# A change to a kernel

A Trainium2 kernel in raw Bass. Each change is traced through the code before it is run; then its result is given, and at the end why.

## The inputs

From the reference program:

~~~python
D_MODEL = 1024
BATCH = 1
SEQ = 256
DEPTH = 2
CTX_LEN = 256
GRID_W = 64
MLA_HEADS = 8
MLA_NOPE = 64
MLA_ROPE = 32
MLA_V = 64
MLA_QK = MLA_NOPE + MLA_ROPE
Q_LORA = 768
KV_LORA = 256
NA_HEADS = 8
NA_DIM = 64
NA_KH = 8
NA_KW = 16
D_FF = 4 * D_MODEL
N_BRANCH = 2
ROPE_BASE = 10000.0
ROPE_PAIRS = MLA_ROPE // 4
EPS = 1e-6
Q_BLOCK = 128
OFF_CQ = N_BRANCH * D_MODEL
OFF_CKV = OFF_CQ + Q_LORA
OFF_KR = OFF_CKV + KV_LORA
OFF_NA = OFF_KR + MLA_ROPE
IN_COLS = OFF_NA + 3 * NA_HEADS * NA_DIM
N_MIXERS = 4
F32 = jnp.float32
ML_HEADS = 4
ML_DK = 256
ML_DV = 512
ML_QK = ML_HEADS * ML_DK
ML_INNER = ML_HEADS * ML_DV
ML_CHUNK = 64
ML_SPLITS = (ML_QK, 2 * ML_QK, 2 * ML_QK + ML_INNER, 2 * ML_QK + 2 * ML_INNER, 2 * ML_QK + 3 * ML_INNER)
ML_PROJ = 2 * ML_QK + 3 * ML_INNER + 4 * ML_HEADS
AT_HEADS = 16
AT_KV_HEADS = 4
AT_GROUP = AT_HEADS // AT_KV_HEADS
AT_HEAD_DIM = 64
AT_WINDOW = 128
AT_BLOCK = 128
AT_Q = AT_HEADS * AT_HEAD_DIM
AT_KV = AT_KV_HEADS * AT_HEAD_DIM
def setup_inputs(seed=0):
    out = dict(first_inputs(seed))
    for name, value in second_inputs(seed + 1).items():
        if name != "x":
            out[name + "_2"] = value
    return out
def setup_inputs(seed=0):
    import zlib
    import numpy as np
    out = dict(_drawn_inputs(seed))
    spreads = {}
    factors = {'g_attn': 3.339,
     'g_qa': 8.0,
     'g_kva': 3.419,
     'g_mla_q': 8.0,
     'g_mla_k': 8.0,
     'g_na_q': 8.0,
     'g_na_k': 8.0,
     'rpb': 8.0,
     'ctx_2': 3.052,
     'ada_b_2': 8.0,
     'norm_g_2': 8.0,
     'ml_head_g_2': 8.0,
     'at_q_g_2': 8.0,
     'at_k_g_2': 8.0,
     'at_sink_2': 8.0}
    for name, (base, spread) in spreads.items():
        noise = np.random.default_rng([zlib.crc32(name.encode()), seed]).standard_normal(out[name].shape)
        drawn = base * np.exp(spread * noise) if base else spread * noise
        out[name] = __import__('jax').numpy.asarray(drawn.astype(out[name].dtype))
    for name, factor in factors.items():
        out[name] = (out[name] * factor).astype(out[name].dtype)
    return out
~~~

## The kernel

This version passes the check below. Parts that the changes do not touch are left out, as marked.

~~~python
from contextlib import ExitStack
import numpy as np
import concourse.bass as bass
from concourse import mybir
F32 = mybir.dt.float32
BF16 = mybir.dt.bfloat16
F32R = mybir.dt.float32r
ALU = mybir.AluOpType
ACT = mybir.ActivationFunctionType
AX = mybir.AxisListType
D = 1024
CTX = 256
# ... lines 13 to 56 left out
    out = np.full((2, 2, 128, 4, 6, GRID_W), NEG, np.float32)
    for q in range(128):
        r, c = q // GRID_W, q % GRID_W
        j0 = min(max(c - NA_KW // 2, 0), GRID_W - NA_KW)
        at = slice(j0 - c + NA_KW - 1, j0 - c + 2 * NA_KW - 1)
        out[:, :, q, :, :, j0:j0 + NA_KW] = rpb[:, :, 5 - r:11 - r, at].reshape(2, 2, 4, 6, NA_KW)
    return out.reshape(2, 2, 128, 4 * 6 * GRID_W)
def zones():
    i = np.arange(128)
    z, x = np.zeros((128, 128)), np.full((128, 128), NEG)
    mf = np.where(i[None, :] <= i[:, None], 0.0, NEG)
    mb = np.where(i[None, :] >= i[:, None], 0.0, NEG)
    return np.concatenate([z, z, z, mf, x, z, z, x, mb, z, z, mb, z], 1).astype(np.float32)
ADA = ([("b", l, v, a) for l in range(2) for v in range(6) for a in range(4)]
       + [("s", l, v, a) for l in range(2) for v in range(3) for a in range(4)])
VECTORS = [ADA[4 * r][:3] for r in range(18)]
MLP_ORDER = [(1, 0), (1, 1), (2, 0), (1, 2), (2, 1), (1, 3), (2, 2), (2, 3)]
AT_START = 8
MLP_PANELS = [(f"ff{kind}", 0, 4 * g + a) for kind, g in MLP_ORDER for a in range(4)]
GATES = [(kind, 0, h) for h in range(4) for kind in ("gm", "gn", "mo")]
AFTER = (GATES + [("wo", 0, 3)] * 2 + MLP_PANELS[3:29] + MLP_PANELS[-2:-1] + MLP_PANELS[-1:] * 3
         + [("no", 1, 3)] + [("wo", 1, 3)] * 7 + [("mq", a) for a in range(2, 4)] + [("mv", 0)] + [("mk", a) for a in range(3)] + [("mo", a) for a in range(2, 8)])
WITH = {key: [AT_START + n for n, x in enumerate(AFTER) if x == key] for key in AFTER}
TURN = WITH[("wo", 1, 3)]
SIDE_AT = {(kind, 1, h): TURN[2 * h - 2 + n] for h in range(1, 4) for n, kind in enumerate(("mo", "no"))}
LATENT_ONLY = [("b", 1, v) for v in range(2, 6)] + [("s", 1, 2)]
LSTM_UNITS = [(h, tile) for h in range(4) for tile in range(4)]
LSTM_VALUES = ([(h, a, tile) for h in range(3) for a in range(2) for tile in range(4) if h or a]
               + [(3, 0, 0), (3, 0, 1), (3, 1, 0), (3, 1, 1), (3, 0, 2), (3, 0, 3), (3, 1, 2), (3, 1, 3)])
LSTM_PIECES = [1, 1, 1, 3, 3, 1, 1, 3, 3, 1, 1, 3, 1, 1, 2, 1, 0, 0, 0]
SUMMED = {AT_START + n for n, key in enumerate(AFTER) if key in MLP_PANELS[3:29] or len(key) == 2 or key in GATES}
SIDE = {("as", k): k % 4 for k in range(8)} | {("ada", i): 4 + n for n, i in enumerate(SIDE_AT.values())}
# ... lines 89 to 96 stand in the diff
        return 8
    if (kind == "ukv" or kind in ("mo", "no") and len(key) == 3 and l == 0 or kind == "wo" and l == 0 and n < 3
            or kind == "ff2" and l == 0 and n < 15 or kind == "mw" and n < 7):
        return 8
    if kind in ("cq", "ckv", "gm", "gn", "ff1") and l == 1 or kind == "ff1" and n < 2 or kind == "mq" and n < 2 or kind == "atz":
        return 120
    return 0
WCOLS = 2304
POOL_PANELS = [("uq", 0, 0), ("uq", 1, 0)]
class Panel:
    def __init__(self, key, src, nk, n, i):
        self.key, self.src, self.nk, self.n, self.i = key, src, nk, n, i
        self.whole = key[0] in ("ada", "as") or key == ("kr", 0, 0)
        self.buf = self.before = self.slot = self.last = None
        self.turn = 0
        self.side = SIDE.get(key)
        self.first = 0 if self.whole else first_column(key)
    def split(self, pair):
        return pair[self.buf][:, self.first:self.first + self.nk * self.n]
    def view(self, t):
        return t[:, 0:self.nk * self.n].rearrange("p (k n) -> p k n", n=self.n)
    def half(self, t, a):
        h = self.nk * self.n // 2
        return t[:, a * h:a * h + h]
    def on_pool(self):
        return self.key in POOL_PANELS
def plan():
    items, late = [], []
    def panel(key, w, k0, nk, n0, n):
        items.append(Panel(key, (*w, k0, n0), nk, n, len(items)))
        while key[0] != "ada" and late:
# ... lines 128 to 139 left out
    def cols(key, w, k0, nk, n0, n1, first=0):
        for a, at in enumerate(range(n0, n1, 256)):
# ... lines 142 to 146 left out
        kind, l, v, q = ADA[i]
# ... lines 148 to 177 left out
        for kind, g in MLP_ORDER:
# ... lines 179 to 225 left out
    def up(self, signal, *names):
        signal.n += 1
        self.mark(signal, *names)
        return signal.sem, 1
# ... lines 230 to 244 left out
        self.psum, self.done, self.of, self.turn, self.held = psum, done, {}, 0, set()
# ... lines 246 to 267 left out
def program(nc, d, out):
    with ExitStack() as ctx:
        uid = [0]
        def name(s):
            uid[0] += 1
            return f"{s}_{uid[0]}"
# ... lines 274 to 277 left out
        pe, ve, se, po = (Signal(sem(n)) for n in ("tensor_done", "vector_done", "scalar_done", "pool_done"))
        done = Done()
        up, mark = done.up, done.mark
        s_const, s_small, s_out = sem("consts_in"), sem("small_in"), sem("out_stored")
        s_x = {"ctx": sem("ctx_in"), "lat": sem("x_in"), "ctx2": sem("ctx2_in")}
        s_raw = [sem("panel_in") for _ in range(NRAW + SIDES)]
        s_zone, s_kept = sem("zones_in"), sem("x_kept")
        s_gates, s_rows = sem("gates_kept"), sem("gate_rows_in")
        s_bias = [sem("bias_in") for _ in range(2)]
# ... lines 287 to 291 left out
        with ExitStack() as st:
            xF = [sb([128, 8, T], F32, st) for _ in range(2)]
        XAh, XAl = sb([128, 8, T], F32R), sb([128, 8, T], F32R)
        raw = [sb([128, PCOLS]) for _ in range(NRAW)]
        whi = [sb([128, WCOLS], F32R) for _ in range(2)]
        wlo = [sb([128, WCOLS], F32R) for _ in range(2)]
        sc = {n: sb([128, 8, 32]) for n in "bs"}
        mod = {("b", l): sb([128, 6, 8, 2]) for l in range(2)} | {("s", l): sb([128, 3, 8, 2]) for l in range(2)}
        arow = [sb([128, 256]) for _ in range(2)]
        parts_of = [sb([128, 1024]) for _ in range(2)]
# ... lines 302 to 304 left out
        work = sb([128, 4, T])
        utmp, utmp2 = [work[:, 0], work[:, 1]], [work[:, 2], work[:, 3]]
# ... lines 307 to 310 left out
        with ExitStack() as mix:
# ... lines 312 to 315 left out
            with ExitStack() as st:
                raw += [sb([128, 2048], F32, st) for _ in range(4)]
# ... lines 318 to 321 left out
            with ExitStack() as st:
# ... lines 323 to 340 left out
                mPT = [sb([128, 2, 512], F32, st) for _ in range(2)]
                mst = [sb([128, 64], F32, st) for _ in range(3)]
                bias = [sb([128, 4, 6, 64], F32, st),
# ... lines 344 to 347 left out
            with ExitStack() as st:
                yF = [sb([128, 8, T], F32, st) for _ in range(2)]
# ... lines 350 to 352 left out
        with ExitStack() as st:
            H = [(sb([128, 8, T], F32R, st), sb([128, 8, T], F32R, st)) for _ in range(2)]
        zone = sb([128, NZONES])
        with ExitStack() as mix:
            hnT = sb([128, 16, T], F32, mix)
            with ExitStack() as st:
                lqT, lkT = sb([128, 8, T], F32, st), sb([128, 8, T], F32, st)
                WT = [sb([128, T], F32, st) for _ in range(2)]
                lg = sb([128, 4, 2, 2, 4], F32, st)
                lf, la, lb = (sb([128, 4, 2, 4], F32, st) for _ in range(3))
# ... lines 363 to 366 left out
                tri = [sb([128, 128], F32, st) for _ in range(2)]
                pre = sb([128, 2, 4, 4], F32, st)
            with ExitStack() as st:
                lYh, lYl = sb([128, 8, T], F32R, st), sb([128, 8, T], F32R, st)
                s1 = [sb([128, T], F32, st) for _ in range(4)]
        with ExitStack() as mix:
# ... lines 373 to 376 left out
            with ExitStack() as st:
# ... lines 378 to 383 left out
                asums, arms, ascr = (sb([128, 2, 16], F32, st) for _ in range(3))
                atabs = sb([128, 2, 4, 2, 32], F32, st)
                nsink = sb([128, 16], F32, st)
                aPT = [sb([128, 2, 512], F32, st) for _ in range(2)]
                marks = sb([128, 3, 128], BF16, st)
                ast = [sb([128, 32], F32, st) for _ in range(3)]
# ... lines 390 to 411 left out
        def head_units(l, kind, qT, kT, vt, base, y, bias_of=None, rms=None):
            units = []
            for q0 in (CTX,) if l else (CTX, 0) if kind == "M" else (0, CTX):
                for p in range(4):
                    at_ = [base(2 * p + g) for g in range(2)]
                    for xs in ((0,), (1,)) if q0 else ((0, 1),):
                        r = slice(q0 + xs[0] * 128, q0 + xs[-1] * 128 + 128)
                        tiles = slice(q0 // 128 + xs[0], q0 // 128 + xs[-1] + 1)
                        units.append(dict(
# ... lines 421 to 424 left out
                            bias=[bias_of(2 * p + g, xs[0]) for g in range(2)] if bias_of and q0 else None,
# ... lines 426 to 433 left out
        def na_units(l):
            return head_units(l, "N", nT["q"], nT["k"], nvt, lambda h: (slice(64 * (h % 2), 64 * (h % 2) + 64), h // 2), (Nh, Nl),
                              lambda h, x: bias[h // 4][:, h % 4, 2 - 2 * x:6 - 2 * x, :].rearrange("p i j -> p (i j)"))
        def at_units():
            halves = [slice(0, 64), slice(64, 128)]
            return [dict(n=4, xs=1, q=[[aqT[pr, p, x * 128:x * 128 + 128]] for pr in halves], k=[akT[pr, p // 2, :] for pr in halves],
                         v=lambda k, g, p=p: vd[:, k, p // 2], bias=None,
# ... lines 441 to 466 left out
        def sync(e):
            e.dma_start(xT[:, :, 0:CTX], d["ctxT"]).then_inc(s_x["ctx"], 16)
            e.dma_start(xT[:, :, CTX:T], d["xT"]).then_inc(s_x["lat"], 16)
            for p in items:
# ... lines 471 to 478 left out
                if p.key == ("cq", 1, 2):
                    e.wait_ge(*done(("x", "n1.1", 7, "l")))
# ... lines 481 to 489 left out
        def tensor(e):
# ... lines 491 to 518 left out
            def key_groups(p):
# ... lines 520 to 522 left out
                for k in range(8):
                    for n, x in ((2 * k, XAh), (2 * k + 1, XAl)):
# ... lines 525 to 543 left out
            def weight_pair(keys, p, xs, parts, s, amid=None):
                c0 = PARTS[parts[0]][0]
                o = [bank(key) for key in keys]
                hi, lo = p.view(p.split(whi)), p.view(p.split(wlo))
                for x in parts:
                    a, b, _ = PARTS[x]
                    for k in range(p.nk):
# ... lines 551 to 554 left out
                        e.wait_ge(*done(("xlo", s, k, x)))
# ... lines 556 to 563 left out
            def weight_four(keys, pair, xs, s, amid=None, parts="cl"):
                c0 = PARTS[parts[0]][0]
                o = [bank(key)[:, 0:T - c0] for key in keys]
                for x in parts:
                    a, b, _ = PARTS[x]
                    for k in range(8):
# ... lines 570 to 577 left out
                        e.wait_ge(*done(("xlo", s, k, x)))
# ... lines 579 to 602 left out
            def tokens_left(key, p, n0, n1, xs, tile, ready=None, among=range(6)):
                o = bank(key, among)[:, 0:n1 - n0]
                hi, lo = p.view(p.split(whi)), p.view(p.split(wlo))
                r = slice(tile * 128, tile * 128 + 128)
                for k in range(p.nk):
# ... lines 608 to 611 left out
                    e.matmul(o, xh[:, r], hi[:, k, n0:n1], start=k == 0, stop=False)
                    e.matmul(o, xh[:, r], lo[:, k, n0:n1], start=False, stop=False)
                    t = e.matmul(o, xl[:, r], hi[:, k, n0:n1], start=False, stop=k == p.nk - 1)
# ... lines 615 to 627 left out
            def xa(k):
                return XAh[:, k, :], XAl[:, k, :]
# ... lines 630 to 636 left out
            def ada(i):
                p = at["ada", i]
                kind, _, _, q = ADA[i]
# ... lines 640 to 669 left out
            def rms(s, x):
                a, b, _ = PARTS[x]
# ... lines 672 to 675 left out
            def turn(s, p, key, xs, parts, c0, amid=(0, 5), vectors=4):
# ... lines 677 to 679 left out
                for x in parts:
                    a, b, _ = PARTS[x]
# ... lines 682 to 685 left out
            def softmax(s, units, PT, beside=None):
                n_u = len(units)
                for i in range(n_u + 3):
# ... lines 689 to 706 left out
                    if 2 <= i < n_u + 2:
# ... lines 708 to 712 left out
                        for g in range(2):
                            for k in range(n):
                                for x in range(xs):
                                    c = (4 * g + k * xs + x) * 64
                                    for hf in range(2):
                                        r = slice(64 * hf, 64 * hf + 64)
                                        t = e.transpose(o[hf][:, c:c + 64],
                                                        work[r, 2 * par + g, (x * n + k) * 128:(x * n + k) * 128 + 128], ident[r, r])
# ... lines 721 to 734 left out
            def first_sums(x):
                a, b, _ = PARTS[x]
                key = ("rms", "n1.0", x)
# ... lines 738 to 760 left out
            def first_features():
                keys = [("cq", 0, c) for c in range(6)]
                o = [bank(key) for key in keys]
                for k in range(8):
                    p = at["cq", 0, k // 2]
                    hi, lo = p.view(p.split(whi)), p.view(p.split(wlo))
                    for x in ("c", "l") if k == 0 else ("cl",):
                        a, b = PARTS[x[0]][0], PARTS[x[-1]][1]
                        e.wait_ge(*done(("lo", p.i, k % 2)))
                        for y in x:
                            e.wait_ge(*done(("xlo", "n1.0", k, y)))
                        for c in range(6):
                            w = slice(c * 128, c * 128 + 128)
                            e.matmul(o[c][:, a:b], hi[:, k % 2, w], XAh[:, k, a:b], start=x == "c", stop=False)
                            e.matmul(o[c][:, a:b], hi[:, k % 2, w], XAl[:, k, a:b], start=False, stop=False)
                            t = e.matmul(o[c][:, a:b], lo[:, k % 2, w], XAh[:, k, a:b], start=False, stop=k == 7)
# ... lines 777 to 785 left out
            def first_layer(l):
# ... lines 787 to 789 left out
                s = f"n1.{l}"
# ... lines 791 to 808 left out
                def latent_sums():
# ... lines 810 to 812 left out
                    for x in range(2):
                        for tile in range(4) if x else tiles:
                            c = tile * 128 - (0 if x else q0)
                            t = e.matmul(o[:, 4 * x + tile:4 * x + tile + 1], work[:, 2 + x, c:c + 128], ones[:, 0:1], start=True, stop=True)
# ... lines 817 to 920 left out
                s, parts = f"n2.{l}", "l" if last else "cl"
# ... lines 922 to 931 left out
                if last:
# ... lines 933 to 936 left out
                    mark(pe, ("xa free", "s0", "c"))
                n = 0
                for kind, g in MLP_ORDER:
                    hh, hl = H[g % 2]
                    for a in range(4):
                        p = at[f"ff{kind}", l, 4 * g + a]
                        if kind == 2 and g == 3 and a == 3:
                            turn("s0" if last else "n1.1", p, ("ff2", l, g), lambda k: (hh[:, k, :], hl[:, k, :]), parts, q0, (0, 6))
# ... lines 945 to 966 left out
                        if last and n == EARLY:
                            rms("s0", "c")
# ... lines 969 to 971 left out
            def lstm_layer():
                s = "s0"
# ... lines 974 to 1023 left out
                for i in range(19):
# ... lines 1025 to 1034 left out
                    left = LSTM_PIECES[i]
                    if left:
                        project()
                        left -= 1
                    if i in ahead:
                        output_gate(*ahead[i])
                    if 1 <= i < 17:
# ... lines 1042 to 1044 left out
                        x0 = work[:, 2 * ((i - 1) % 2), 0:n]
# ... lines 1046 to 1048 left out
                    for _ in range(left):
# ... lines 1050 to 1067 left out
                for g in range(2):
# ... lines 1069 to 1082 left out
                    for a in range(4):
                        p = at["mw", 4 * g + a]
                        if g == 1 and a == 3:
                            turn("s1", p, ("mw", g), lambda k: (lYh[:, k, :], lYl[:, k, :]), "cl", 0)
# ... lines 1087 to 1095 left out
            def attention_layer():
                s = "s1"
                pair = [at["atkv", a] for a in range(2)]
                for x in "cl":
                    tiles = [t for t in range(4) if PARTS[x][0] <= t * 128 < PARTS[x][1]]
                    o = [bank(("atkv", tile)) for tile in tiles]
                    for k in range(8):
# ... lines 1103 to 1109 left out
                        e.wait_ge(*done(("xlo", s, k, x)))
                        for v, tile in zip(o, tiles):
                            r = slice(tile * 128, tile * 128 + 128)
                            e.matmul(v, XAh[:, k, r], hi[:, k % 4, :], start=k == 0, stop=False)
                            e.matmul(v, XAh[:, k, r], lo[:, k % 4, :], start=False, stop=False)
                            t = e.matmul(v, XAl[:, k, r], hi[:, k % 4, :], start=False, stop=k == 7)
# ... lines 1116 to 1195 left out
        def scalar(e):
# ... lines 1197 to 1217 left out
                    e.activation(arow[r % 2][:, :], banks(("ada", r))[:, 0:256], ACT.Copy).then_inc(*up(se, ("row", r), ("read", ("ada", r))))
            def beside(p):
                for i in WITH.get(p.key, []):
                    ada_out(i)
            def stat(s, k, parts, free=()):
                a, b = PARTS[parts[0]][0], PARTS[parts[-1]][1]
                if k == 0:
                    for x in free:
                        e.wait_ge(*done(x))
                for x in parts:
                    if k >= 3:
                        e.wait_ge(*done(("sum+", s, k - 2, x)))
                    if (s, x) != ("s0", "c"):
                        e.wait_ge(*done(("x", s, k, x)))
                o = utmp[k % 2][:, a:b] if k else utmp2[0][:, a:b]
                e.activation(o, xT[:, k, a:b], ACT.Square).then_inc(*up(se, *[("sq", s, k, x) for x in parts]))
            def rms(s, x):
                a, b, _ = PARTS[x]
                key = ("rms", s, x)
                e.wait_ge(*done("ones"))
                if (s, x) == ("s0", "c"):
                    own()
                    e.activation(root[:, :], epst[:, :], ACT.Sqrt).then_inc(*up(se))
                e.wait_ge(*done(("full", key)))
                e.activation(rst[:, a:b], banks(key)[:, a:b], ACT.Sqrt, scale=1.0 / D, bias=epst[:, 0:1]).then_inc(
                    *up(se, ("rt", s, x), ("read", key)))
            def shifted(s, k, x, kind, l, vb):
                a, b, m = PARTS[x]
                if k == 0 and s != "n1.0":
                    e.wait_ge(*done(("mod", kind, l, vb)))
                    e.wait_ge(*done(("xa free", s, x)))
# ... lines 1249 to 1256 stand in the diff
                    e.activation(root[:, :], epst[:, :], ACT.Sqrt).then_inc(*up(se))
                p2 = items[next_weight(p)] if p.nk == 4 else None
                for j in range(2):
                    stat(s, 6 + j, parts[0])
                    if s == "n2.1" and not j:
                        hi(p2, (0,))
                if s == "n2.1":
                    ada_out(TURN[2])
                elif p2 and len(parts) == 1:
                    hi(p2, (0,))
                rms(s, parts[0])
                if p2 and len(parts) == 1:
                    hi(p2, (1,))
                    nxt[0] = p2.i + 1
                if len(parts) == 2:
                    soon = s == "n1.1"
                    if soon:
                        stat(s, 6, "l")
                    for k in range(8):
                        shifted(s, k, "c", kind, l, vb)
                        if k in (1, 3) and not (soon and k == 3):
                            stat(s, 7 if soon or k == 3 else 6, "l")
                        if p2 and k in (3, 5):
                            hi(p2, (k // 4,))
                        if k == 5:
                            rms(s, "l")
                    if p2:
                        nxt[0] = p2.i + 1
                    else:
                        begin(p)
                for k in range(8):
                    shifted(s, k, "l", kind, l, vb)
            def turned(s, parts):
                for x in parts:
                    for k in (6, 7):
                        e.wait_ge(*done(("xlo", s, k, x)))
# ... lines 1293 to 1295 left out
            def softmax(s, units, PT, st, beside):
                nm, rs = st[0], st[1]
                n_u, spot = len(units), spots(units)
                for i in range(n_u + 3):
# ... lines 1300 to 1308 left out
                    if i < n_u:
# ... lines 1310 to 1312 left out
                        for g in range(2):
                            for x in range(u["xs"]):
# ... lines 1315 to 1317 left out
                                e.activation(work[:, 2 * par + g, x * w:x * w + w], banks(("s", s, i, g))[:, x * w:x * w + w], ACT.Exp,
                                             scale=sc_, bias=nm[:, c:c + 1], accum_out=rs[:, c:c + 1]).then_inc(*up(se, *names))
# ... lines 1320 to 1333 left out
            def first_layer(l):
# ... lines 1335 to 1338 left out
                s = f"n1.{l}"
# ... lines 1340 to 1352 left out
                turned(s, "cl")
                for x, kind in enumerate(("ckv", "cq") if last else ("cq", "ckv")):
                    h, gain, c0, acc, n_p = (cqh, S(f"gqa{l}"), q0, 2, 3) if kind == "cq" else (ckh, S(f"gkva{l}"), 0, 3, 1)
                    for a in range(n_p):
                        begin(at["cq", 0, 3] if kind == "cq" and not l else at[kind, l, max(a, 1) if kind == "ckv" and last else a])
                        for j in range(2):
# ... lines 1359 to 1366 left out
                            o = work[:, j, 0:T - c0] if c else work[:, acc, 0:T - c0]
# ... lines 1368 to 1372 left out
                def latent_roots():
                    key = ("lsums", l)
                    e.wait_ge(*done(("full", key)))
                    for x, n_c in enumerate((6, 2)):
                        r = slice(0 if x else tiles[0], 4)
                        e.activation(lrms[:, x, r], banks(key)[:, 4 * x + r.start:4 * x + 4], ACT.Sqrt, scale=1.0 / (128 * n_c),
                                     bias=epst[:, 0:1]).then_inc(*up(se, ("lrt", l), ("read", key)))
# ... lines 1380 to 1388 left out
                for n, a in (("q", 0), ("q", 1), ("k", 0), ("k", 1)):
# ... lines 1390 to 1401 left out
                    if a == 1:
# ... lines 1403 to 1406 left out
                        for tile in tl:
                            e.activation(work[:, tile, :].rearrange("p (c t) -> p c t", c=4), ntok(n, tile), ACT.Square).then_inc(
# ... lines 1409 to 1425 left out
                sq = [work[:, 2 * i:2 * i + 2, :].rearrange("p a t -> p (a t)")[:, 0:768].rearrange("p (h e) -> p h e", e=96)
# ... lines 1427 to 1476 left out
                e.dma_start(bias[0].rearrange("p h i j -> p (h i j)"), d["window"][l, 0]).then_inc(s_bias[0], 16)
                begin(at["na", l, 5])
                units = mla_units(l) + na_units(l)
                def among_units(i):
# ... lines 1481 to 1483 left out
                    if i == len(units) // 2 - 1:
                        e.wait_ge(*done(("m scores", l)))
                        e.dma_start(bias[1].rearrange("p h i j -> p (h i j)"), d["window"][l, 1]).then_inc(s_bias[1], 16)
# ... lines 1487 to 1515 left out
                s, parts = f"n2.{l}", "l" if last else "cl"
# ... lines 1517 to 1527 left out
                after = "s0" if last else "n1.1"
                m = n = 0
                def context_piece(n):
                    if n < 8:
                        if n == 0:
                            e.wait_ge(s_x["ctx2"], 16)
                        stat("s0", n, "c", [("ylo", l, 7)])
                    elif n == EARLY:
                        rms("s0", "c")
                    elif n <= EARLY + 8:
                        shifted("s0", n - EARLY - 1, "c", "s", 0, 0)
                for kind, g in MLP_ORDER:
                    for a in range(4):
                        begin(at[f"ff{kind}", l, 4 * g + (1 if (kind, g, a) == (1, 0, 0) else a)])
                        if kind == 2 and g == 3 and a == 3:
                            if last:
                                turn("s0", "s", 0, 0, "l", at["mq", 0])
                            else:
                                turn("n1.1", "b", 1, 0, "cl", at["ckv", 1, 0])
# ... lines 1547 to 1568 left out
            def lstm_layer():
                s = "s0"
                def gates(i):
                    n = lstm_width(LSTM_UNITS[i][1])
                    for dr in range(2):
                        x = work[:, 2 * (i % 2) + dr, 0:n]
                        e.wait_ge(*done(("gm", i, dr)))
                        e.activation(x, x, ACT.Exp, bias=col[:, i % 4, dr:dr + 1]).then_inc(*up(se, ("gx", i, dr)))
# ... lines 1577 to 1581 left out
                turned(s, "cl")
                for kind, dst, sc_ in (("mq", lqT, 0.0625), ("mk", lkT, 1.0)):
# ... lines 1584 to 1599 left out
                    if kind == "mq":
# ... lines 1601 to 1608 left out
                        e.activation(la[:, :, :, :], la[:, :, :, :], ACT.Ln, bias=1.0).then_inc(*up(se, "gate ln"))
# ... lines 1610 to 1617 left out
                for i in range(19):
                    left = LSTM_PIECES[i]
                    if left:
                        project()
                        left -= 1
# ... lines 1623 to 1631 left out
                    for _ in range(left):
# ... lines 1633 to 1654 left out
                for g in range(2):
                    for a in range(4):
                        begin(at["mo", 4 * g + a])
                        for j in range(2):
# ... lines 1659 to 1661 left out
                            out(key, s1[j][:, :], banks(key), ACT.Sigmoid, ("lsig", 8 * g + 2 * a + j))
                        beside(at["mo", 4 * g + a])
                        begin(at["mz", 4 * g + a])
                        for j in range(2):
# ... lines 1666 to 1668 left out
                            e.activation(s1[2 + j][:, :], banks(key), ACT.Sigmoid).then_inc(*up(se, ("zsig", c)))
# ... lines 1670 to 1672 left out
                            e.activation(lYh[:, 2 * a + j, :], s1[2 + j][:, :], ACT.Copy).then_inc(*up(se, ("lyhi", c)))
                        beside(at["mz", 4 * g + a])
                    for a in range(4):
                        begin(at["mw", 4 * g + a])
                        if g == 1 and a == 3:
                            turn("s1", "s", 1, 0, "cl", at["atkv", 0])
                        elif g == 1:
                            for j in range(2):
                                stat("s1", 2 * a + j, "cl", [("lylo", 1, 7)])
            def attention_layer():
                turned("s1", "cl")
# ... lines 1684 to 1693 left out
                for tile in range(4):
                    e.activation(work[:, tile, 0:256].rearrange("p (h e) -> p h e", e=64), qk[:, tile], ACT.Square).then_inc(
# ... lines 1696 to 1751 left out
            def first_square(x, k):
                a, b, _ = PARTS[x]
                e.activation(mF[:, k, a:b], xT[:, k, a:b], ACT.Square).then_inc(*up(se, ("first square", x, k)))
            def first_root(x):
                a, b, _ = PARTS[x]
                key = ("rms", "n1.0", x)
                e.wait_ge(*done(("full", key)))
                e.activation(rst[:, a:b], banks(key)[:, a:b], ACT.Sqrt, scale=1.0 / D, bias=epst[:, 0:1]).then_inc(
                    *up(se, ("rt", "n1.0", x), ("read", key)))
# ... lines 1761 to 1783 left out
        def vector(e):
# ... lines 1785 to 1796 left out
            def lo(p, a):
                e.wait_ge(*done(("hi", p.i, a)))
                e.tensor_tensor(p.half(p.split(wlo), a), p.half(raw[p.slot], a), p.half(p.split(whi), a).bitcast(F32),
                                ALU.subtract).then_inc(*up(ve, ("lo", p.i, a)))
            def lo_eighth(p, n):
                e.wait_ge(*done(("hi", p.i, n // 4)))
                hi, lo_, w = (t[:, n * 256:n * 256 + 256] for t in (p.split(whi), p.split(wlo), raw[p.slot]))
                e.tensor_tensor(lo_, w, hi.bitcast(F32), ALU.subtract).then_inc(*up(ve, *[("lo", p.i, n // 4)][:n % 4 == 3]))
            def lo_to(i):
                while nxt[0] <= min(i, len(items) - 1):
                    p = items[nxt[0]]
                    for a in range(2):
                        if not p.whole and not p.on_pool() and p.key != ("atw", 0):
# ... lines 1810 to 1813 left out
            def rows_out():
                for r in range(rows[0], taken[0] // 4):
                    kind, l, v, _ = ADA[4 * r]
# ... lines 1817 to 1854 left out
                own()
                stt(m, m, 1.0, S(gain).unsqueeze(2).to_broadcast([128, 8, 2]), ALU.add, ALU.mult, ("fold", kind, l, v))
            def stat(s, k, parts):
                if k:
                    a, b = PARTS[parts[0]][0], PARTS[parts[-1]][1]
                    for x in parts:
                        e.wait_ge(*done(("sq", s, k, x)))
                        if k == 1:
                            e.wait_ge(*done(("sq", s, 0, x)))
                    own()
                    tt(utmp2[0][:, a:b], utmp2[0][:, a:b], utmp[k % 2][:, a:b], ALU.add, *[("sum+", s, k, x) for x in parts],
                       *[("sum", s, x) for x in parts if k == 7])
            def rms(s, x):
                a, b, _ = PARTS[x]
                e.wait_ge(*done(("rt", s, x)))
                e.reciprocal(rst[:, a:b], rst[:, a:b]).then_inc(*up(ve))
                own()
            def scaled(s, k, x, kind, l, vs):
                a, b, m = PARTS[x]
                if k >= 4:
                    e.wait_ge(*done(("xlo", s, k - 4, x)))
                stt(work[:, k % 4, a:b], xT[:, k, a:b], mod[kind, l][:, vs, k, m:m + 1], rst[:, a:b], ALU.mult, ALU.mult, ("u", s, k, x))
            def left(s, k, x, kind, l, vb):
                a, b, m = PARTS[x]
                e.wait_ge(*done(("xhi", s, k, x)))
                stt(XAl[:, k, a:b], work[:, k % 4, a:b], mod[kind, l][:, vb, k, m:m + 1], XAh[:, k, a:b].bitcast(F32), ALU.add,
                    ALU.subtract, ("xlo", s, k, x))
            def modulate(s, x, kind, l, vs, vb, mid):
                for k in range(0, 8, 2):
                    scaled(s, k, x, kind, l, vs)
                    scaled(s, k + 1, x, kind, l, vs)
# ... lines 1886 to 1891 stand in the diff
                    lo(first, 0)
                stat(s, 6, parts[0])
                last(1, parts[0])
                stat(s, 7, parts[0])
                if s != "s0":
                    lo(first, 1)
                else:
                    lo(pair, 0)
                soon = s == "n1.1"
                if soon:
                    last(0, "l")
                rms(s, parts[0])
                if s == "s0":
                    lo(pair, 1)
                nxt[0] = pair.i + 1
                def among_context(k, after):
                    if k == 0 and after:
                        last(1 if soon else 0, "l")
                    if k == 0 and soon and not after:
                        stat(s, 6, "l")
                    if k == 2 and not after:
                        stat(s, 7 if soon else 6, "l")
                    if k == 2 and after and not soon:
                        last(1, "l")
                    if k == 4 and not after and not soon:
                        stat(s, 7, "l")
                    if k >= 4 and after:
                        lo(pair, k // 2 - 2)
                def among_latent(k, after):
                    if s == "n2.1" and k in (2, 4) and not after:
                        lo(pair, k // 2 - 1)
                if len(parts) == 2:
                    modulate(s, "c", kind, l, vs, vb, among_context)
                    rms(s, "l")
                modulate(s, "l", kind, l, vs, vb, among_latent)
            def residual(s, j, key, kind, l, v, parts):
                c0 = PARTS[parts[0]][0]
                e.wait_ge(*done(("full", key)))
                own()
                for x in parts:
                    a, b, m = PARTS[x]
# ... lines 1933 to 1952 left out
            def rope(x1, x2, tab, tm, *names):
# ... lines 1954 to 1957 left out
                tt(x1, tm[0], tm[1], ALU.subtract)
                tt(x2, tm[2], tm[3], ALU.add, *names)
            def softmax(s, units, st, beside):
                nm, rs = st[0], st[1]
                n_u, spot = len(units), spots(units)
                def maximum(i):
# ... lines 1964 to 1968 left out
                    if u["bias"]:
                        e.wait_ge(*u["bready"])
                        near = st[2][:, spot[i]]
                        for g in range(2):
                            v = banks(("s", s, i, g))[:, 256:512]
                            e.tensor_tensor_reduce(v, v, u["bias"][g], 1.0, NEG, ALU.add, ALU.max, near[:, g:g + 1]).then_inc(*up(ve))
# ... lines 1975 to 1987 left out
                def scale(i):
# ... lines 1989 to 1994 left out
                    for g in range(2):
                        for x in range(u["xs"]):
                            v = work[:, 2 * par + g, x * w:x * w + w]
                            c = g * u["xs"] + x
                            ts(v, v, r[:, c:c + 1], None, ALU.mult, None, ("p", s, i - 1))
                for i in range(n_u + 4):
# ... lines 2001 to 2007 left out
                    if i >= 4 and units[i - 4]["yh"] is not None:
                        u, key = units[i - 4], ("o", s, i - 4)
                        e.wait_ge(*done(("oh", s, i - 4)))
                        tt(u["yl"], banks(key)[:, 0:128 * u["xs"]], u["yh"].bitcast(F32), ALU.subtract, ("read", key), u["y"])
# ... lines 2012 to 2018 left out
            def gate_lo(c):
                e.wait_ge(*done(("ayhi", c)))
                tt(aYl[:, c, :], sz[:, c, :], aYh[:, c, :].bitcast(F32), ALU.subtract, ("aylo", c))
            def first_layer(l):
# ... lines 2023 to 2026 left out
                s = f"n1.{l}"
                if not l:
                    for k in range(8):
# ... lines 2030 to 2034 left out
                        if k:
                            left(s, k, "c", "b", 0, 0)
                        left(s, k, "l", "b", 0, 0)
# ... lines 2038 to 2043 left out
                for kind in ("ckv", "cq") if last else ("cq", "ckv"):
                    h, lo_, gain, c0, acc, n_p = ((cqh, cql, S(f"gqa{l}"), q0, 2, 3) if kind == "cq" else
                                                  (ckh, ckl, S(f"gkva{l}"), 0, 3, 1))
                    for a in range(n_p):
                        begin(at["cq", 0, 3] if kind == "cq" and not l else at[kind, l, max(a, 1) if kind == "ckv" and last else a])
                        for j in range(2):
# ... lines 2050 to 2052 left out
                            if c:
                                own()
                                v = work[:, acc, 0:T - c0]
                                tt(v, v, work[:, j, 0:T - c0], ALU.add, ("sq+", kind, l, c), ("sq+", kind, l))
                            stt(lo_[:, c, c0:T], banks(key)[:, 0:T - c0], gain[:, c:c + 1], h[:, c, c0:T].bitcast(F32), ALU.mult,
                                ALU.subtract, ("read", key), ("cqlo" if kind == "cq" else "cklo", l, c))
# ... lines 2059 to 2072 left out
                for n, a in (("q", 1), ("k", 1)):
# ... lines 2074 to 2079 left out
                    for tile in tl:
                        e.wait_ge(*done(("nsq", l, n, tile)))
                        e.tensor_reduce(nss[n][:, 0, tile], work[:, tile, :].rearrange("p (h e) -> p h e", e=64), AX.X,
# ... lines 2083 to 2100 left out
                sq = [work[:, 2 * i:2 * i + 2, :].rearrange("p a t -> p (a t)")[:, 0:768].rearrange("p (h e) -> p h e", e=96)
# ... lines 2102 to 2149 left out
                for h in range(4):
# ... lines 2151 to 2162 left out
                    for j in range(2):
# ... lines 2164 to 2172 left out
                        tt(gYl[:, c, q0:T], u, gYh[:, c, q0:T].bitcast(F32), ALU.subtract, ("ylo", l, c))
                s = f"n2.{l}"
# ... lines 2175 to 2177 left out
                parts = "l" if last else "cl"
# ... lines 2179 to 2193 left out
                after = "s0" if last else "n1.1"
                m = n = 0
                def context_first(n):
                    if n == EARLY:
                        rms("s0", "c")
                    elif EARLY < n <= EARLY + 8:
                        scaled("s0", n - EARLY - 1, "c", "s", 0, 1)
                def context_second(n):
                    if n < 8:
                        stat("s0", n, "c")
                    elif EARLY < n <= EARLY + 8:
                        left("s0", n - EARLY - 1, "c", "s", 0, 0)
                for kind, g in MLP_ORDER:
                    for a in range(4):
# ... lines 2208 to 2219 left out
                        for j in range(2):
                            c = 2 * a + j
                            if kind == 1:
# ... lines 2223 to 2229 left out
                                tt(H[g % 2][1][:, c, q0:T], v, H[g % 2][0][:, c, q0:T].bitcast(F32), ALU.subtract, ("hlo", l, g, c))
# ... lines 2231 to 2243 left out
            def lstm_layer():
                s = "s0"
# ... lines 2246 to 2250 left out
                def gates(i):
                    h, tile = LSTM_UNITS[i]
                    n = lstm_width(tile)
                    for dr in range(2):
                        x = work[:, 2 * (i % 2) + dr, 0:n]
# ... lines 2256 to 2264 left out
                        tt(ec, m, Bs[:, tile, dr * 4 + h:dr * 4 + h + 1], ALU.subtract, ("ge", i, dr))
# ... lines 2266 to 2284 left out
                tt(lf[:, :, :, :], lb[:, :, :, :], la[:, :, :, :], ALU.subtract)
# ... lines 2286 to 2290 left out
                for a in range(4):
# ... lines 2292 to 2295 left out
                    if a == 0:
# ... lines 2297 to 2301 left out
                        for tile in range(4):
                            tt(la[:, tile], lg[:, tile, :, 0, :], Bs[:, tile].rearrange("p (a h) -> p a h", a=2), ALU.subtract, "gate a")
# ... lines 2304 to 2310 left out
                for i in range(19):
                    if i < 16:
                        n = lstm_width(LSTM_UNITS[i][1])
                        x0, x1 = (work[:, 2 * (i % 2) + dr, 0:n] for dr in range(2))
# ... lines 2315 to 2332 left out
                    left = LSTM_PIECES[i]
                    if left:
                        project()
                        left -= 1
                    if i < 15:
                        gates(i + 1)
                    for _ in range(left):
# ... lines 2340 to 2351 left out
                for g in range(2):
                    for a in range(4):
                        vector_part(at["mo", 4 * g + a])
                        begin(at["mo", 4 * g + a])
                        for j in range(2):
# ... lines 2357 to 2359 left out
                            stt(hnT[:, c, :], hnT[:, c, :], S("mlhg")[:, c:c + 1], s1[j][:, :], ALU.mult, ALU.mult)
                        vector_part(at["mz", 4 * g + a])
                        begin(at["mz", 4 * g + a])
                        for j in range(2):
                            c = 8 * g + 2 * a + j
                            u = s1[2 + j][:, :]
# ... lines 2366 to 2371 left out
                            tt(lYl[:, 2 * a + j, :], u, lYh[:, 2 * a + j, :].bitcast(F32), ALU.subtract, ("lylo", g, 2 * a + j))
                    for a in range(4):
                        if g == 1 and a == 3:
                            rows_out()
                            fold("s", 1, 1, "gnorm1")
                            turn("s1", "s", 1, 1, 0, "cl", lambda j, x: residual("s1", 6 + j, ("mw", 1, 6 + j, x), "s", 0, 2, x),
# ... lines 2378 to 2380 left out
                        for j in range(2):
                            residual("s1", 2 * a + j, ("mw", g, 2 * a + j), "s", 0, 2, "cl")
                            if g == 1:
                                stat("s1", 2 * a + j, "cl")
            def attention_layer():
                s = "s1"
                tmp = work[:, :, :].rearrange("p a t -> p (a t)")
# ... lines 2388 to 2406 left out
                for tile in range(4):
                    e.wait_ge(*done(("aksq", tile)))
                    e.tensor_reduce(ass_[:, 0, tile], work[:, tile, 0:256].rearrange("p (h e) -> p h e", e=64), AX.X,
# ... lines 2410 to 2468 left out
            def first_pair(x, j):
                a, b, _ = PARTS[x]
# ... lines 2471 to 2473 left out
                m, o = mod["b", 0], psum[:, 6 if k else 5, 4 * k:4 * k + 4]
                e.wait_ge(*done(("first columns", k)))
                tt(m[:, 0, k, :], o[:, 0:2], S("bada0")[:, k:k + 1].to_broadcast([128, 2]), ALU.add)
                stt(m[:, 1, k, :], o[:, 2:4], scale1[:, k:k + 1], S("gattn0")[:, k:k + 1].to_broadcast([128, 2]), ALU.add, ALU.mult)
            ts(scale1[:, :], S("bada0")[:, 8:16], 1.0, None, ALU.add, None)
            e.wait_ge(s_const, 16)
            e.tensor_reduce(summer[:, :], ident.rearrange("p (j n) -> p n j", n=32), AX.X, ALU.add).then_inc(*up(ve, "summer"))
            for j in range(4):
                first_pair("c", j)
            for j in range(2):
                first_pair("l", j)
            rms("n1.0", "c")
            for j in range(2, 4):
                first_pair("l", j)
            first_mod(0)
            own()
            scaled("n1.0", 0, "c", "b", 0, 1)
            lo(at["cq", 0, 0], 0)
            left("n1.0", 0, "c", "b", 0, 0)
            rms("n1.0", "l")
            first_layer(0)
            first_layer(1)
            lstm_layer()
            attention_layer()
        def gpsimd(e):
            def lo(p):
                for a in range(2):
                    e.wait_ge(*done(("hi", p.i, a)))
                    e.tensor_tensor(p.half(p.split(wlo), a), p.half(raw[p.slot], a), p.half(p.split(whi), a).bitcast(F32),
                                    ALU.subtract).then_inc(*up(po, ("lo", p.i, a)))
            def rsqrt(o, i, ready, *names):
                e.wait_ge(*done(ready))
# ... lines 2506 to 2518 stand in the diff
                for i in range(len(units) + 3):
                    if 1 <= i <= len(units):
                        r, es = ast[1][:, spot[i - 1]], ast[2][:, spot[i - 1]]
                        e.wait_ge(*done(("exp", "A", i - 1)))
                        e.tensor_tensor(r, r, es, ALU.add).then_inc(*up(po, ("den", "A", i - 1)))
                    if i < len(units):
                        m, es = ast[0][:, spot[i]], ast[2][:, spot[i]]
                        e.wait_ge(*done(("max", "A", i)))
                        e.tensor_tensor(es, m, units[i]["sink"], ALU.add).then_inc(*up(po, ("sink", "A", i)))
                    if i % 2 == 0 and 4 <= i < 18:
                        c = i // 2 - 2
                        e.wait_ge(*done(("az", c)))
                        e.tensor_copy(aYh[:, c, :], sz[:, c, :]).then_inc(*up(po))
                        e.wait_ge(po.sem, po.n)
                        e.tensor_tensor(aYl[:, c, :], sz[:, c, :], aYh[:, c, :].bitcast(F32), ALU.subtract).then_inc(
                            *up(po, ("aylo", c)))
            e.memset(pick[:, :, :], 0.0).then_inc(*up(po))
            e.wait_ge(po.sem, po.n)
            for x in range(2):
# ... lines 2538 to 2555 stand in the diff
        for engine in (tensor, scalar, vector, gpsimd):
            engine(Tally())
        for signal in (pe, ve, se, po):
            signal.n = 0
        done.counting = False
        block = ctx.enter_context(nc.Block())
        block.sync(sync)
        block.tensor(tensor)
        block.vector(vector)
        block.scalar(scalar)
        block.gpsimd(gpsimd)
def kernel(**inputs):
    import numpy as _np
    import concourse.bacc as _bacc
    from concourse import mybir as _mybir
    from concourse.bass_utils import run_bass_kernel_spmd as _run
    x = {k: _np.asarray(v) for k, v in inputs.items()}
    small = _np.zeros((128, NSMALL), _np.float32)
    def put(name, a):
        small[:, SMALL[name][0]:SMALL[name][1]] = a
    def cols(a):
        return a.reshape(-1, 128).T
    for name, lat, con in (("c1", x["c"][0], x["c_ctx"]), ("c2", x["c_2"][0], x["c_ctx_2"])):
        put(name, _np.stack([cols(lat), cols(con)], 2).reshape(128, 16))
    for l in range(2):
        for name, key in (("bada", "b_ada"), ("gattn", "g_attn"), ("gqa", "g_qa"), ("gkva", "g_kva"), ("gmlp", "g_mlp"),
                          ("badas", "ada_b_2"), ("gnorm", "norm_g_2")):
            put(f"{name}{l}", cols(x[key][l]))
        put(f"gmq{l}", x["g_mla_q"][l][None, :])
        put(f"gmk{l}", x["g_mla_k"][l][None, :])
        for name, key in (("gmqc", "g_mla_q"), ("gmkc", "g_mla_k")):
            g = _np.ones((128, 2), _np.float32)
# ... lines 2588 to 2619 left out
~~~

## The check

Each version is built for the chip and then run in the instruction-level simulator with its race detector on. The run must end, and the outputs must be finite and agree with the reference within bounds. A version can fail by a data race, a semaphore race, a deadlock, NaN or inf, wrong values, a read of memory that it has not written, or a refusal by the build. The simulator fills memory that was never written with NaN and refuses most reads of bytes that still belong to an earlier tile.

## Change 1, to the kernel above

~~~diff
--- before.py
+++ after.py
@@ -89,8 +89,6 @@
 SIDES = 10
 PARTS = {"c": (0, CTX, 1), "l": (CTX, T, 0)}
 EARLY = 8
-def on_pool(s, k, x):
-    return k % 2 == 1 and (s, x) != ("s0", "c") and s != "n1.0"
 def first_column(key):
     kind, l, n = key[0], key[1], key[-1]
     if kind in ("uq", "mv") or kind == "na" and n >= 4:
@@ -1249,8 +1247,6 @@
                 e.wait_ge(*done(("u", s, k, x)))
                 u, shift = work[:, k % 4, a:b], mod[kind, l][:, vb, k, m:m + 1]
                 e.activation(XAh[:, k, a:b], u, ACT.Identity, bias=shift).then_inc(*up(se, ("xhi", s, k, x)))
-                if on_pool(s, k, x):
-                    e.activation(u, u, ACT.Identity, bias=shift).then_inc(*up(se, ("xhi", s, k, x)))
             def turn(s, kind, l, vb, parts, p):
                 if s != "s0":
                     own()
@@ -1886,6 +1882,7 @@
                     mid(k, False)
                     left(s, k, x, kind, l, vb)
                     mid(k, True)
+                    left(s, k + 1, x, kind, l, vb)
             def turn(s, kind, l, vs, vb, parts, last, first, pair):
                 last(0, parts[0])
                 if s != "s0":
@@ -2506,13 +2503,6 @@
                 e.tensor_scalar(o, i, EPS, None, ALU.add).then_inc(*up(po))
                 e.wait_ge(po.sem, po.n)
                 e.tensor_tensor(o, o, power[:, :], ALU.pow).then_inc(*up(po, *names))
-            def norm_mod(s, parts):
-                for x in parts:
-                    a, b, _ = PARTS[x]
-                    for k in range(1, 8, 2):
-                        e.wait_ge(*done(("xhi", s, k, x)))
-                        e.tensor_tensor(XAl[:, k, a:b], work[:, k % 4, a:b], XAh[:, k, a:b].bitcast(F32), ALU.subtract).then_inc(
-                            *up(po, ("xlo", s, k, x)))
             def sink_units():
                 units = at_units()
                 spot = spots(units)
@@ -2538,18 +2528,13 @@
                 e.memset(pick[:, x, x:x + 1], 1.0).then_inc(*up(po, "pick"))
             for l in range(2):
                 q0 = CTX if l else 0
-                if l:
-                    norm_mod("n1.1", "cl")
                 lo(at["uq", l, 0])
-                norm_mod(f"n2.{l}", "l" if l else "cl")
             e.wait_ge(*done(("ff2 end", 1, 3)))
             e.wait_ge(*done(("sum", "s0", "l")))
             e.dma_start(zone[:, :], d["zones"]).then_inc(s_zone, 16)
-            norm_mod("s0", "l")
             for i in range(16):
                 ssc = col[:, i % 4, 14:15]
                 rsqrt(ssc, ssc, ("h mean", i), ("h root", i))
-            norm_mod("s1", "cl")
             sink_units()
         for signal in (pe, ve, se, po):
             signal.n = 0
~~~

### Trace

1. Hunks in order.
 - (a) The function `on_pool(s, k, x)` goes; the method `Panel.on_pool` stays.
 - (b) Scalar `shifted` loses its second activation, which wrote `u + shift` back to `work[:, k % 4, a:b]` for odd k and marked `("xhi", s, k, x)` again.
 - (c) Vector `modulate` gains `left(s, k + 1, x, kind, l, vb)` after `mid(k, True)`; it touches `work`, `mod`, `XAh`, `XAl` and marks `("xlo", s, k + 1, x)` on `ve`.
 - (d) Pool loses the helper `norm_mod`.
 - (e) Pool loses its calls for n1.1, n2.0, n2.1, s0 and s1, with their waits on `xhi`.

2. Does any `xlo` now lack a producer, or have two? `norm_mod` made k = 1, 3, 5, 7. `modulate` steps k = 0, 2, 4, 6 and now makes k and k+1, so all eight. For ("s0","c"), `context_second` calls `left` for n-EARLY-1 = 0..7, and Pool was called with "l" alone for s0; that is untouched. For n1.0, `first_layer(0)` calls `left` itself, and Pool had no call. The printed `turn` calls `modulate` for "c" only when `len(parts) == 2`, then for "l", which matches the removed lists. The vector call for n2.l stands in left-out lines. The scalar loop that feeds it is the same generic `turn`.

3. Is the arithmetic of the new call right? With (b) gone, `u` stays `xT*scale*rst`. `left` computes `(work + shift) - XAh`, with `XAh` the rounded `u + shift`. Had (b) stayed, the shift would be added twice; it did not. Even k already had this form: one SBUF pointer scalar and two SBUF tensors, all 128 partitions starting at 0. Starts lie in one quadrant, so the Trainium skill's warning about two inputs in different quadrants does not apply.

4. Which write does the odd `left` need to see? `e.wait_ge(*done(("xhi", s, k, x)))` now names the single activation that writes `XAh`. That activation waited on `("u", s, k, x)`, so the vector write of `work` is also complete by then. The Trainium skill says that a same-engine read after a write on VectorE is not safe without a semaphore; the path ve → se → ve supplies it. `mod[..., vb, ...]` is covered by the scalar wait `("mod", kind, l, vb)` at k = 0, ahead of every `xhi`.

5. Can `XAl` for odd k be overwritten while TensorE reads the older values? `shifted` at k = 0 waits `("xa free", s, x)`, and `xhi` for k = 1..7 comes later on the same engine. Vector therefore inherits that order through `xhi`, as Pool did.

6. Reuse of the four `work` slots, first trip to last:
 - k=0: scaled 0, 1; left 0; left 1.
 - k=2: scaled 2, 3; left 2; left 3.
 - k=4: scaled 4 waits `xlo` 0 and scaled 5 waits `xlo` 1, both marked earlier on Vector's own queue.
 - k=6: scaled 6 and 7 wait `xlo` 2 and 3.

 No wait names a later increment of its own queue. The scalar read of slot k precedes `xhi` k, which precedes `xlo` k. After the phase, `turned` waits `xlo` 6 and 7, both now on `ve`, before Scalar writes `work` again.

7. Could Vector's new wait form a cycle with Scalar? Take n1.1 (`soon`), part "c".
 - Scalar: stat 6 "l", shifted 0, shifted 1, stat 7 "l", shifted 2, 3, hi(p2, 0), shifted 4, 5, hi(p2, 1), rms "l", shifted 6, 7.
 - Vector at k=0: scaled 0, 1; stat 6 "l"; left 0; last(1, "l"); left 1. `xhi` 1 comes before Scalar's stat 7, which needs `x` 7 from last(1, "l"), already issued.
 - k=2: stat 7 "l" needs `sq` 7, after shifted 1; left 2; left 3 needs only shifted 3.
 - k=4: left 4; lo(pair, 0) needs hi(p2, 0), issued after shifted 3; left 5 needs shifted 5.

 At k=6, left 6 needs shifted 6, after Scalar's rms "l". That needs TensorE's sums, fed by stat 7 at k=2. lo(pair, 1) has hi(p2, 1) before that rms. Left 7 then follows.

8. The same for s1, where `soon` is false. mid(0, True) is last(0, "l"), giving `x` 6; left 1 needs shifted 1, which precedes Scalar's stat 6. mid(2, False) does stat 6; mid(2, True) last(1, "l"); left 3 needs shifted 3, which precedes stat 7. mid(4, False) does stat 7 before left 4. No circle. For n2.1, `among_latent` puts lo(pair, 0) and lo(pair, 1) at k = 2 and 4, while Scalar issued both `hi` halves ahead of its latent loop. For s0 both `lo` calls precede the modulation.

9. What if TensorE wants odd `xlo` before it supplies something Vector now waits for first? Left 5 stands behind lo(pair, 0), left 7 behind lo(pair, 1). Those need `hi` halves whose weight buffer must be free of its earlier panel. The exact buffer waits in `hi`, and TensorE's place for rms "l", are left out. What is printed: left 6 already stood behind lo(pair, 0), and last(1, "l") consumes the old phase's closing output before lo(pair, 0) is reached. Where `p2` is None, u 6 was already issued behind lo(pair, 0), so hi(pair, 0) cannot depend on Scalar's later `begin(p)`. For half 1 no printed line joins the buffer to `xlo` 7; a residual doubt, not a finding.

10. Does Pool running ahead expose a race? `lo(at["uq", l, 0])` waits `hi` for each half, so Scalar's own wait for the buffer still precedes Pool's write. The zones DMA waits `("ff2 end", 1, 3)` and `("sum", "s0", "l")`. `rsqrt` waits `("h mean", i)`, then its own semaphore between its two instructions. `sink_units` waits `exp`, `max` and `az` by name before each access. None used the order of `norm_mod`, and Pool no longer touches `work`, `XAh` or `XAl`.

11. Do counts or names break? `("xhi", ...)` has one mark, on `se`; `("xlo", ...)` changes sender to `ve`, and readers use `e.wait_ge(*done(...))`, which carries semaphore and value. The tally pass runs the same functions, so counts are recomputed. All printed uses of the removed `on_pool` and `norm_mod` are gone; `p.on_pool()` is the method.

12. Weighing: no race, missing producer or cycle appears in the printed lines. The riskiest new access is the odd `left` reading `XAh` and `work` while writing `XAl`, closed by `e.wait_ge(*done(("xhi", s, k, x)))`, with `xa free` ahead of it. The remaining risk is a deadlock through unseen buffer waits at left 7. The forecast is that the version passes, with Vector carrying work that Pool used to do.

Verdict before the run: it passes the check (chance of passing: 92 in 100).

### Result

The version passed the check. It also gave the right result on a Trainium2 chip.

## Why change 1 passed

A near version failed with a data race:

~~~text
RaceCondition: Single-core race (core 0)
WRITE(t_40) without proper synchronization with prior op WRITE(t_40) which is Pool instruction #11, but this WRITE is only synchronized with Pool instructions through #10.
Prior Instruction I-21956 :  PL TensorTensor wait:S[scalar_done_3]>=368 out=[dt.float32r@t_40_set+512:[[4096, 128], [1, 256]]] in=[dt.float32@t_62_set+512:[[2048, 128], [1, 256]], dt.float32@t_39_set+512:[[4096, 128], [1, 256]]] op=AluOpType.subtract  update:S[pool_done_4]++1
[cut]
~~~

From that version to this one:

~~~diff
--- before.py
+++ after.py
@@ -90,6 +90,4 @@
 PARTS = {"c": (0, CTX, 1), "l": (CTX, T, 0)}
 EARLY = 8
-def on_pool(s, k, x):
-    return False
 def first_column(key):
     kind, l, n = key[0], key[1], key[-1]
@@ -1250,6 +1248,4 @@
                 u, shift = work[:, k % 4, a:b], mod[kind, l][:, vb, k, m:m + 1]
                 e.activation(XAh[:, k, a:b], u, ACT.Identity, bias=shift).then_inc(*up(se, ("xhi", s, k, x)))
-                if on_pool(s, k, x):
-                    e.activation(u, u, ACT.Identity, bias=shift).then_inc(*up(se, ("xhi", s, k, x)))
             def turn(s, kind, l, vb, parts, p):
                 if s != "s0":
@@ -2508,11 +2504,4 @@
                 e.wait_ge(po.sem, po.n)
                 e.tensor_tensor(o, o, power[:, :], ALU.pow).then_inc(*up(po, *names))
-            def norm_mod(s, parts):
-                for x in parts:
-                    a, b, _ = PARTS[x]
-                    for k in range(1, 8, 2):
-                        e.wait_ge(*done(("xhi", s, k, x)))
-                        e.tensor_tensor(XAl[:, k, a:b], work[:, k % 4, a:b], XAh[:, k, a:b].bitcast(F32), ALU.subtract).then_inc(
-                            *up(po, ("xlo", s, k, x)))
             def sink_units():
                 units = at_units()
@@ -2540,16 +2529,11 @@
             for l in range(2):
                 q0 = CTX if l else 0
-                if l:
-                    norm_mod("n1.1", "cl")
                 lo(at["uq", l, 0])
-                norm_mod(f"n2.{l}", "l" if l else "cl")
             e.wait_ge(*done(("ff2 end", 1, 3)))
             e.wait_ge(*done(("sum", "s0", "l")))
             e.dma_start(zone[:, :], d["zones"]).then_inc(s_zone, 16)
-            norm_mod("s0", "l")
             for i in range(16):
                 ssc = col[:, i % 4, 14:15]
                 rsqrt(ssc, ssc, ("h mean", i), ("h root", i))
-            norm_mod("s1", "cl")
             sink_units()
         for signal in (pe, ve, se, po):
~~~

The easiest break was leaving two writers on the odd slices of `XAl`. Vector's new `left(s, k + 1, x, kind, l, vb)` writes `XAl[:, k, a:b]` for odd k. Pool's `norm_mod` wrote the same slices behind the same wait, `("xhi", s, k, x)`, and no printed wait ordered the two writes. This version removes `norm_mod` and its calls, so every printed write of the odd slices is Vector's, the untouched cases included. That write stands behind `e.wait_ge(*done(("xhi", s, k, x)))`, and so behind `xa free`.

The near version had `on_pool` return False but kept `norm_mod`. Its message names Pool instruction I-21956, a subtract that writes t_40 at +512 for 256 columns. That fits `XAl` with k = 1, part "c". The second writer is not named; it is likely Vector's `left`, synchronized with Pool only through #10. The rule comes from the message: two writes to the same bytes need an order. The skill pages agree that engines are ordered only by semaphores.

Pool's subtraction there would also have lacked the shift, since `work` held only `u`; the message shown does not report that wrong value.

The trace in hindsight. Step 10 with step 2 decided it: Pool no longer touches `XAl`, and Vector makes all eight `xlo`. Step 5 gave the order against TensorE's older reads. Step 7 took `hi(p2, 0)` for n1.1 without a printed `nk`, so that part is a guess. Step 9 rested on left-out buffer waits and left a doubt about left 7. Step 10's buffer claim, "Scalar's own wait for the buffer still precedes", also rests on left-out lines. The pass settles the deadlock doubt in the simulator, and the right result on the chip shows no hang in that run.

To carry over. When work moves from one engine to another, check that the old engine's write is removed along with the new one's arrival. Then check that the moved write carries every wait the old one had, without a circle on its new queue.
